# Reordering of the first up-projection factor products and of the activation sums that feed them

A Trainium2 kernel in Tile, reviewed for correctness before it was run.

## The reference

~~~python
import math
import jax, jax.numpy as jnp
from jax import lax
import numpy as np
D_MODEL = 2048
BATCH = 1
SEQ = 512
DEPTH = 1
CHUNK = 64
LEFT_CHUNKS = 8
BAND = LEFT_CHUNKS + 1
MIX_WIDTH = D_MODEL
ATTN_WIDTH = MIX_WIDTH // 2
POOL_WIDTH = MIX_WIDTH - ATTN_WIDTH
HEAD_DIM = 128
N_HEADS = ATTN_WIDTH // HEAD_DIM
REL_CLIP = 128
POOL_WINDOWS = (2, 4, 8, 16)
N_POOL_GROUPS = len(POOL_WINDOWS)
POOL_GROUP = POOL_WIDTH // N_POOL_GROUPS
IN_WIDTH = 3 * ATTN_WIDTH + POOL_WIDTH
D_FF = 5632
CONV_WIDTH = 3
NORM_EPS = 1e-6
kernel_name = "hybrid_chunked_attn_multiscale_pool_convffn"
def rms_norm(x, g):
    xf = x.astype(jnp.float32)
    y = xf * lax.rsqrt(jnp.mean(xf * xf, axis=-1, keepdims=True) + NORM_EPS)
    return (y * g.astype(jnp.float32)).astype(x.dtype)
def _band_bias_index():
    q_pos = np.arange(CHUNK) + LEFT_CHUNKS * CHUNK
    k_pos = np.arange(BAND * CHUNK)
    rel = np.clip(q_pos[:, None] - k_pos[None, :], -REL_CLIP, REL_CLIP)
    return (rel + REL_CLIP).astype(np.int32)
def chunked_attention(q, k, v, rel_bias):
    B, S, H, Dh = q.shape
    N = S // CHUNK
    qc = q.reshape(B, N, CHUNK, H, Dh)
    pad = ((0, 0), (LEFT_CHUNKS * CHUNK, 0), (0, 0), (0, 0))
    kc = jnp.pad(k, pad).reshape(B, N + LEFT_CHUNKS, CHUNK, H, Dh)
    vc = jnp.pad(v, pad).reshape(B, N + LEFT_CHUNKS, CHUNK, H, Dh)
    scale = 1.0 / math.sqrt(Dh)
    scores = jnp.concatenate(
        [jnp.einsum('bnqhd,bnkhd->bnhqk', qc, kc[:, j:j + N],
                    preferred_element_type=jnp.float32) for j in range(BAND)],
        axis=-1) * scale
    bias = rel_bias.astype(jnp.float32)[:, _band_bias_index()]
    scores = scores + bias[None, None]
    key_chunk = np.repeat(np.arange(BAND), CHUNK)
    valid = (jnp.arange(N)[:, None] + key_chunk[None, :]) >= LEFT_CHUNKS
    scores = jnp.where(valid[None, :, None, None, :], scores, jnp.float32(-1e30))
    probs = jax.nn.softmax(scores, axis=-1).astype(v.dtype)
    out = 0.0
    for j in range(BAND):
        out = out + jnp.einsum('bnhqk,bnkhd->bnqhd',
                               probs[..., j * CHUNK:(j + 1) * CHUNK], vc[:, j:j + N])
    return out.reshape(B, S, H, Dh)
def multiscale_pool(u, pool_w, pool_scale):
    B, S, _ = u.shape
    uf = u.astype(jnp.float32)
    cs = jnp.cumsum(uf, axis=1)
    pos_count = jnp.arange(1, S + 1, dtype=jnp.float32)
    groups = []
    for g, w in enumerate(POOL_WINDOWS):
        sl = slice(g * POOL_GROUP, (g + 1) * POOL_GROUP)
        csg = cs[..., sl]
        shifted = jnp.pad(csg, ((0, 0), (w, 0), (0, 0)))[:, :S]
        count = jnp.minimum(pos_count, jnp.float32(w))[None, :, None]
        groups.append((csg - shifted) / count - uf[..., sl])
    pooled = jnp.stack(groups, axis=2).astype(u.dtype)
    mixed = jnp.einsum('bsgc,gcd->bsgd', pooled, pool_w).reshape(B, S, POOL_WIDTH)
    return mixed * pool_scale
def causal_dwconv(u, conv_w, conv_b):
    S = u.shape[1]
    up = jnp.pad(u, ((0, 0), (CONV_WIDTH - 1, 0), (0, 0)))
    out = conv_b
    for t in range(CONV_WIDTH):
        out = out + up[:, t:t + S] * conv_w[t]
    return out
def setup_inputs(seed: int = 0) -> dict:
    key = jax.random.key(seed)
    ks = jax.random.split(key, 16)
    f32 = jnp.float32
    nrm = lambda k, shape, s: jax.random.normal(k, shape, f32) * s
    gain = lambda k, n: 1.0 + 0.02 * jax.random.normal(k, (DEPTH, n), f32)
    return {
        "x": nrm(ks[0], (BATCH, SEQ, D_MODEL), 1.0),
        "pre_mix_g": gain(ks[1], D_MODEL),
        "w_in": nrm(ks[2], (DEPTH, D_MODEL, IN_WIDTH), D_MODEL ** -0.5),
        "rel_bias": nrm(ks[3], (DEPTH, N_HEADS, 2 * REL_CLIP + 1), 0.1),
        "pool_w": nrm(ks[4], (DEPTH, N_POOL_GROUPS, POOL_GROUP, POOL_GROUP), POOL_GROUP ** -0.5),
        "pool_scale": gain(ks[5], POOL_WIDTH),
        "w_o": nrm(ks[6], (DEPTH, MIX_WIDTH, D_MODEL), MIX_WIDTH ** -0.5),
        "post_mix_g": gain(ks[7], D_MODEL),
        "pre_ffn_g": gain(ks[8], D_MODEL),
        "w_up": nrm(ks[9], (DEPTH, D_MODEL, 2 * D_FF), D_MODEL ** -0.5),
        "conv_w": nrm(ks[10], (DEPTH, CONV_WIDTH, 2 * D_FF), CONV_WIDTH ** -0.5),
        "conv_b": nrm(ks[11], (DEPTH, 2 * D_FF), 0.01),
        "w_down": nrm(ks[12], (DEPTH, D_FF, D_MODEL), D_FF ** -0.5),
        "post_ffn_g": gain(ks[13], D_MODEL),
    }
def reference(x, pre_mix_g, w_in, rel_bias, pool_w, pool_scale, w_o, post_mix_g,
              pre_ffn_g, w_up, conv_w, conv_b, w_down, post_ffn_g):
    B, S, _ = x.shape
    for l in range(DEPTH):
        h = rms_norm(x, pre_mix_g[l])
        z = h @ w_in[l]
        q = z[..., :ATTN_WIDTH].reshape(B, S, N_HEADS, HEAD_DIM)
        k = z[..., ATTN_WIDTH:2 * ATTN_WIDTH].reshape(B, S, N_HEADS, HEAD_DIM)
        v = z[..., 2 * ATTN_WIDTH:3 * ATTN_WIDTH].reshape(B, S, N_HEADS, HEAD_DIM)
        u = z[..., 3 * ATTN_WIDTH:]
        a = chunked_attention(q, k, v, rel_bias[l]).reshape(B, S, ATTN_WIDTH)
        p = multiscale_pool(u, pool_w[l], pool_scale[l])
        m = jnp.concatenate([a, p], axis=-1) @ w_o[l]
        x = x + rms_norm(m, post_mix_g[l])
        h = rms_norm(x, pre_ffn_g[l])
        up = causal_dwconv(h @ w_up[l], conv_w[l], conv_b[l])
        y = (jax.nn.gelu(up[..., :D_FF], approximate=True) * up[..., D_FF:]) @ w_down[l]
        x = x + rms_norm(y, post_ffn_g[l])
    return x
_drawn_inputs = setup_inputs
def setup_inputs(seed=0):
    import zlib
    import numpy as np
    out = dict(_drawn_inputs(seed))
    spreads = {}
    factors = {'pre_mix_g': 3.249,
     'rel_bias': 5.425,
     'pool_scale': 3.342,
     'post_mix_g': 3.428,
     'pre_ffn_g': 3.434,
     'conv_b': 6.831,
     'post_ffn_g': 4.813}
    for name, (base, spread) in spreads.items():
        noise = np.random.default_rng([zlib.crc32(name.encode()), seed]).standard_normal(out[name].shape)
        drawn = base * np.exp(spread * noise) if base else spread * noise
        out[name] = __import__('jax').numpy.asarray(drawn.astype(out[name].dtype))
    for name, factor in factors.items():
        out[name] = (out[name] * factor).astype(out[name].dtype)
    return out
~~~

## The kernel before

This version passed the check below.

Parts that the change does not touch are left out, as marked.

~~~python
import math
from contextlib import ExitStack, nullcontext
import concourse.bass as bass
import concourse.tile as tile
from concourse import mybir
from concourse._compat import with_exitstack
from concourse.masks import make_identity
F32 = mybir.dt.float32
F32R = mybir.dt.float32r
AF = mybir.ActivationFunctionType
ALU = mybir.AluOpType
AX = mybir.AxisListType
P = 128
S = 512
D = 2048
NT = S // P
KD = D // P
CHUNK = 64
HEADS = 8
DH = 128
ATTN = HEADS * DH
WINDOWS = (2, 4, 8, 16)
F = 5632
KF = F // P
EPS = 1e-6
WARM = 9
NU = KF // 2
PLAIN = 1
CU = 4
AHEAD = 3
SCALE = 1.0 / math.sqrt(DH)
PAD = 16
WIDE = S + 64
V_PREMIX = 0
V_PREFFN = V_PREMIX + KD
V_PSCALE = V_PREFFN + KD
V_CONV = V_PSCALE + 8
V_ALL = V_CONV + 4 * 2 * KF
# ... lines 39 to 42 left out
class Weights:
    def __init__(self, specs, load, made, ahead, raws):
        self.specs, self.load, self.made, self.ahead, self.tiles, self.used = specs, load, made, ahead, [], 0
        self.limit, self.raws, self.loaded = len(specs), raws, []
    def prefetch(self, n=None):
        self.prefetch_to(self.used + (self.ahead if n is None else n))
    def prefetch_to(self, upto):
        upto = min(self.limit, upto)
        while len(self.tiles) < upto:
            while len(self.loaded) < min(self.limit, len(self.tiles) + 1 + self.raws):
                self.loaded.append(self.load(*self.specs[len(self.loaded)]))
            self.tiles.append(self.made(*self.loaded[len(self.tiles)]))
    def get(self, name, ahead=None):
        assert self.specs[self.used][0] == name, (self.specs[self.used][0], name)
        self.used += 1
# ... lines 58 to 62 left out
def encoder_layer(ctx: ExitStack, tc: tile.TileContext, x, xT, vecs, rel, post_mix, post_ffn,
# ... lines 64 to 66 left out
    const = ctx.enter_context(tc.tile_pool(name="const", bufs=1))
    phase = ctx.enter_context(ExitStack())
    big = phase.enter_context(tc.tile_pool(name="big", bufs=1))
    mixing = ctx.enter_context(ExitStack())
    psum = ctx.enter_context(tc.tile_pool(name="psum", bufs=8, space=bass.MemoryType.PSUM))
    dram = ctx.enter_context(tc.tile_pool(name="dram", bufs=1, space=bass.MemoryType.DRAM))
    def place(pool, n):
        pool.tile([P, n // 4], F32, tag="place", bufs=1, name="place")
    place(const, 96)
    def bank(name):
        return psum.tile([P, 512], F32, tag="ps", name=name)
    def acc8(name, which, dt=F32):
        return acc.tile([P, 2048], dt, tag="acc" + which, bufs=2, name=name)
    def raw4(name):
        return big.tile([P, 1024], F32, tag="raw", bufs=5, name=name)
    def w4(name):
        return big.tile([P, 1024], F32R, tag="w4", bufs=8, name=name)
    vec = const.tile([P, V_ALL], F32, name="vec")
    nc.sync.dma_start(vec[:, :V_CONV], vecs[:, :V_CONV])
    ident = const.tile([P, P], F32, name="ident")
    make_identity(nc, ident)
    ones = const.tile([P, 1], F32, name="ones")
    nc.vector.memset(ones, 1.0)
    early = const.tile([P, P], F32, name="early")
    nc.vector.memset(early, 0.0)
    table = const.tile([P, 1], F32, name="table")
    nc.scalar.activation(table, ones, AF.Copy)
    mhalf = const.tile([P, NT], F32, name="mhalf")
# ... lines 95 to 109 left out
    def load_w(name, src, a, b):
# ... lines 111 to 115 left out
        return name, raw, n, a
    def round_w(name, raw, n, a):
        hi, lo = w4(name + "h"), w4(name + "l")
        split(hi[:, :n], lo[:, :n], raw[:, :n])
# ... lines 120 to 138 left out
    def new_pair(name, a, b):
        return big.tile([P, 2, a, b], F32R, tag="hT", bufs=4, name=name)
    AT = (1, 0), (2, 3)
    def new_gT():
        return [big.tile([P, 4, 4, S // 2], F32R, tag="hT", bufs=4, name=f"gT{i}") for i in range(4)]
# ... lines 144 to 171 left out
    VORDER = tuple(range(8)), (4, 5, 6, 7, 0, 1, 2, 3)
# ... lines 173 to 178 left out
    WO = 1, 2, 5, 3, 6, 7, 4
    wo_sum = {i: [dram.tile([P, 8, 512], F32, name=f"wt{i}{cc}") for cc in range(2)] for i in (5, 6, 7, 4)}
# ... lines 181 to 191 left out
    READY = (0, 1), (1, 1), (0, 2)
    ready_w = {at: [dram.tile([P, CU, S], F32, name=f"rw{at[0]}{at[1]}{p}") for p in "hl"] for at in READY}
    ready_parts = [(at, j) for at in READY for j in range(2)]
    specs = v_specs(0)
    FIRST_PART = len(specs)
# ... lines 197 to 213 left out
    first_sum = {i: [dram.tile([P, CU, S], F32, name=f"t{i}{cc}") for cc in range(2)] for i in (5, 7, 6, 4)}
    def sums_in_dram():
        def pace():
            v = const.tile([P, 1], F32, tag="pace", bufs=4, name="pace")
# ... lines 218 to 250 left out
    RR = const.tile([P, 2, S], F32, name="RR")
    R, ssum = RR[:, 0, :], RR[:, 1, :]
    rt = const.tile([P, NT], F32, name="rt")
    T = S // 2
    hsum, early_x, mixing_w = (ctx.enter_context(ExitStack()) for _ in range(3))
    place(hsum.enter_context(tc.tile_pool(name="place_ph", bufs=1, side="right")), 224)
    ph = hsum.enter_context(tc.tile_pool(name="ph", bufs=1, side="right", reuse_waits="tile"))
    px = early_x.enter_context(tc.tile_pool(name="px", bufs=1, reuse_waits="tile"))
    ms = {i: ph.tile([P, 8, 2, T], F32R, tag=f"s{i}", name=f"s{i}") for i in (5, 3, 6)}
    xt = {q: px.tile([P, 4, S], F32, tag=f"x{q}", name=f"xT{q}") for q in (2, 3, 0, 1)}
# ... lines 261 to 283 left out
    zqk = [dram.tile([P, 2, S], F32, name=f"zqk{h}") for h in range(HEADS)]
    vd = [dram.tile([P, NT, 512], F32, name=f"vd{i}") for i in range(2)]
    pooled = dram.tile([P, 6, S], F32, name="pooled")
# ... lines 287 to 308 left out
    def scaled(q):
        for kb in range(4 * q, 4 * q + 4):
            v = xt[q][:, kb % 4, :]
            with tc.issue_after(last_split):
                if kb == 8:
                    nc.scalar.activation(ssum, v, AF.Square)
                else:
                    sq = px.tile([P, S], F32, tag="sq", bufs=2, name="sq")
# ... lines 317 to 321 left out
    def x_sums():
        for i in range(2):
            yield from scaled(2 + i)
            yield from scaled(i)
            a11, a21, a12, a22 = (xt[2 * k + i][:, :, t * T:(t + 1) * T] for k in range(2) for t in range(2))
            def keep(n, v):
                split(*(ms[n][:, 4 * i:4 * i + 4, p, :] for p in range(2)), v)
            nc.vector.tensor_sub(a22, a22, a21)
# ... lines 330 to 337 left out
    class Pairs:
        RAW, AHEAD = 8, 4
# ... lines 340 to 347 left out
        def load(self, k, i):
            def raw(what, tile_, m, kh):
                load_w.last = nc.sync.dma_start(tile_, w_qk[k + 1, m, kh]).ins
                self.raw[k, what] = tile_
            if i == 1:
                raw("x", raw4("wx") if not k else p0.tile([P, 1024], F32, tag="wx", bufs=3, name="wx"), 0, 0)
# ... lines 354 to 356 left out
            elif i == 5:
                raw("y", raw4("wy") if k else p0.tile([P, 1024], F32, tag="wx", bufs=3, name="wy"), 1, 1)
# ... lines 359 to 375 left out
        def prefetch(self, n):
# ... lines 377 to 384 left out
            if over > 0:
                weights.prefetch_to(FIRST_PART + 1 + over)
        def get(self):
            while self.order[self.used][0] is None:
                self.used += 1
# ... lines 390 to 396 left out
    for n, _ in enumerate(v_steps(0, psv)):
# ... lines 398 to 401 left out
        if n == 9:
# ... lines 403 to 405 left out
            p0 = mixing_w.enter_context(tc.tile_pool(name="p0", bufs=1, reuse_waits="tile"))
# ... lines 407 to 409 left out
    def z_tile():
        return p0.tile([P, 2, S], F32, tag="z", bufs=2, name="z")
# ... lines 412 to 417 left out
    BANK = {1: "a", 6: "a", 7: "a", 4: "a", 5: "g", 3: "g", 2: "d"}
    FIRST = 1, 5, 2
    TURNED = 6, 7, 4
# ... lines 421 to 426 left out
    def qk_tile(tag, n, bufs=1):
        return p0.tile([P, n, 2, T], F32, tag=tag, bufs=bufs, name=tag)
# ... lines 429 to 462 left out
    def restore():
        for i in range(2):
            v = p0.tile([P, 1024], F32, tag="wx", bufs=3, name=f"xr{i}").rearrange("p (a b) -> p a b", a=4)
# ... lines 466 to 489 left out
    acc = mixing.enter_context(tc.tile_pool(name="acc", bufs=1, reuse_waits="tile"))
# ... lines 491 to 493 left out
    with tc.tile_pool(name="p1", bufs=2, reuse_waits="tile") as p1:
        def t512(tag, dt=F32, bufs=2):
            return p1.tile([P, S], dt, tag=tag, bufs=bufs, name=tag)
        recip = p1.tile([P, len(WINDOWS), PAD], F32, name="recip", bufs=1)
# ... lines 498 to 501 left out
        for tag, bufs in (("u", 1), ("us", 2)):
            p1.tile([P, WIDE], F32, tag=tag, bufs=bufs, name="place")
        t512("bias", bufs=2)
        for tag, dt in (("zq", F32), ("qkh", F32R), ("qkl", F32R)):
            p1.tile([P, 2, S], dt, tag=tag, bufs=1, name="place")
        pth = p1.tile([P, 1408], F32R, tag="pth", bufs=1, name="pth")
        ptl = p1.tile([P, 1408], F32R, tag="ptl", bufs=1, name="ptl")
        PT_AT, PT_Q = (0, 512, 896, 1152), (0, P, 2 * P, 2 * P)
# ... lines 510 to 527 left out
        def load_z(h):
            state["z", h] = p1.tile([P, 2, S], F32, tag="zq", bufs=1, name="zq")
            with tc.issue_after(load_w.last if h == 1 else restore.last):
                nc.sync.dma_start(state["z", h], zqk[h])
        def ready_head(h):
# ... lines 533 to 535 left out
            pair = [p1.tile([P, 2, S], F32R, tag="qk" + p, bufs=1, name="qk" + p) for p in "hl"]
# ... lines 537 to 549 left out
        def scores(h):
# ... lines 551 to 559 left out
            for t in range(NT):
                n, ps = (t + 1) * P, products[t]
                s = t512("s", bufs=4)
                nc.vector.scalar_tensor_tensor(s[:, :n], ps[:, :n], SCALE, bias[:, S - n:],
                                               op0=ALU.mult, op1=ALU.add)
                nm = p1.tile([P, 1], F32, tag="st", bufs=16, name="nm")
                nc.vector.tensor_reduce(nm, s[:, :n], axis=AX.X, op=ALU.max, negate=True)
                sm = p1.tile([P, 1], F32, tag="st", bufs=16, name="sm")
                nc.scalar.activation(s[:, :n], s[:, :n], AF.Exp, bias=nm, accum_out=sm)
                rs = p1.tile([P, 1], F32, tag="st", bufs=16, name="rs")
# ... lines 570 to 592 left out
        def pool_keep(g, j, ps):
            w = WINDOWS[g]
            u = p1.tile([P, WIDE], F32, tag="u", bufs=1, name="u")[:, :PAD + S]
# ... lines 596 to 598 left out
            while step < w:
                nxt = p1.tile([P, WIDE], F32, tag="us", bufs=2, name="us")[:, :PAD + S]
# ... lines 601 to 604 left out
            edge = p1.tile([P, PAD], F32, tag="uf", bufs=4, name="uf")
# ... lines 606 to 608 left out
            nc.vector.scalar_tensor_tensor(d[:, PAD:], cur[:, 2 * PAD:], 1.0 / w, u[:, 2 * PAD:],
                                           op0=ALU.mult, op1=ALU.subtract)
            hi, lo = t512(f"dh{j}", F32R, 1), t512(f"dl{j}", F32R, 1)
            split(hi, lo, d)
            state["pool", g, j] = hi, lo
        def pool_mix(g, keep_):
            w = weights.get(f"pm{g}")
            d = [state.pop(("pool", g, a)) for a in range(2)]
            for j in range(2):
# ... lines 618 to 687 left out
        def wo_left(name, k, t, tiles=None):
# ... lines 689 to 691 left out
            parts = tiles
            for i, v in enumerate(half(k, t)):
                split(*(w[:, 4 * i:4 * i + 4, :] for w in parts), v)
            return parts
        ready_tiles, step = {}, [0]
        def ready_step():
            n, step[0] = step[0], step[0] + 1
            for b, (at, j) in enumerate(ready_parts):
                begin = 5 * b
                if n == begin:
# ... lines 702 to 712 left out
        ONTO = 6, 3, 7, 4
        def wo_product(i, cc, left, between=None):
            at = 2 * cc + (4 if i in (2, 5, 3) else 0)
            ps = wo_banks[at:at + 2]
            for q in range(4):
                w = weights.get(f"wo{i}_{cc}_{q}")
                for j in range(2):
                    kb = 2 * q + j
# ... lines 721 to 727 left out
            return ps
        a11 = wo_left("a11", 0, 0)
        pool_keep(3, 1, u7)
        ps1 = [wo_product(1, cc, a11) for cc in range(2)]
        pool_mix(3, keep_mix)
        a12 = wo_left("a12", 1, 0)
    x2d = [dram.tile([P, D], F32, name=f"x2d{t}") for t in range(2, NT)]
    place(ctx.enter_context(tc.tile_pool(name="place", bufs=1, side="right")), 224)
    summed = ctx.enter_context(ExitStack())
    sums_pool = summed.enter_context(tc.tile_pool(name="ps", bufs=1, side="right", reuse_waits="tile"))
    p3 = mixing.enter_context(tc.tile_pool(name="p3", bufs=1, reuse_waits="tile"))
    def h8(n, name, dt=F32):
        return sums_pool.tile([P, 2048], dt, tag=f"h{n}", name=name)
    if True:
        y11, y12, y21, y22 = (h8(n, f"y{at}").rearrange("p (a b) -> p a b", a=2)
                              for n, at in enumerate((11, 12, 21, 22)))
        gain = h8(4, "gain")
        nc.sync.dma_start(gain, post_mix[None, :].to_broadcast([P, D]))
        small = p3.tile([P, 64], F32, name="small")
# ... lines 747 to 760 left out
        def square(v, total):
            junk = p3.tile([P, D // 2], F32, tag="junk", name="junk")
# ... lines 763 to 771 left out
        for cc in range(2):
            add_out(y11, cc, wo_product(2, cc, a12))
        for v, w in zip(half(0, 0), half(0, 1)):
            nc.vector.scalar_tensor_tensor(v, v, -1.0, w, op0=ALU.mult, op1=ALU.subtract)
        s2 = wo_left("s2", 0, 0)
        for t in range(2):
# ... lines 778 to 781 left out
        for v, w in zip(half(1, 0), half(0, 0)):
            nc.vector.scalar_tensor_tensor(v, v, -1.0, w, op0=ALU.mult, op1=ALU.subtract)
        s4 = wo_left("s4", 1, 0)
        for cc in range(2):
            copy_out(y12, cc, wo_product(3, cc, s4))
        for v, w in zip(half(0, 0), half(1, 1)):
            nc.vector.scalar_tensor_tensor(v, v, -1.0, w, op0=ALU.mult, op1=ALU.subtract)
        s3 = wo_left("s3", 0, 0)
        a22 = wo_left("a22", 1, 1, [acc8(f"a22{p}", "A", F32R).rearrange("p (a b) -> p a b", a=8) for p in "hl"])
        def finish(y, cc, ps, t0, l, at):
            add_out(y, cc, ps)
# ... lines 793 to 795 left out
        def norm(t0):
            r = rm[:, t0:t0 + 2, :]
            nc.vector.reduce_sum(r[:, :, 0], ssq[:, t0:t0 + 2, :], axis=AX.X)
            nc.vector.tensor_scalar(r[:, :, 0], r[:, :, 0], 1.0 / D, EPS, op0=ALU.mult, op1=ALU.add)
            nc.gpsimd.tensor_tensor(r[:, :, 0], r[:, :, 0], mhalf[:, :2], op=ALU.pow)
            nc.vector.tensor_scalar_mul(r[:, :, 1], r[:, :, 0], -1.0)
# ... lines 802 to 805 left out
        def x2(t0, y, l, cs):
            for t in range(2):
                v = xn[t0 + t][:, l * D // 2 + cs.start:l * D // 2 + cs.stop]
                nc.vector.scalar_tensor_tensor(v, y[:, t, cs], rm[:, t0 + t, l:l + 1], v, op0=ALU.mult, op1=ALU.add)
        def keep_x(t0, behind=None):
            for t in range(t0, t0 + 2):
# ... lines 812 to 815 left out
        def norm_x(t0):
            r = rn[:, t0:t0 + 2]
            nc.vector.reduce_sum(r, ssq2[:, t0:t0 + 2, :], axis=AX.X)
            nc.vector.tensor_scalar(r, r, 1.0 / D, EPS, op0=ALU.mult, op1=ALU.add)
            nc.gpsimd.tensor_tensor(r, r, mhalf[:, :2], op=ALU.pow)
        hn, wholes = {}, {}
        def quarter(k, t, i):
            return tuple(hT[2 * k + i][:, :, at, :] for at in AT[t])
        def turn_back(t0, pair, ps):
# ... lines 825 to 834 left out
            if pair % 2:
                i = pair // 2 % 2
                split(*quarter(pair // 4, t0 // 2, i), v[:, 4 * i:4 * i + 4, :])
        def whole_tile(v):
            return v.rearrange("p (a b) -> p a b", a=8)
# ... lines 840 to 850 left out
        for t in range(2):
            hn[t] = h8(t, f"hn{t}")
            for l in range(2):
                cs = slice(l * D // 2, (l + 1) * D // 2)
                nc.scalar.activation(hn[t][:, cs], xn[t][:, cs], AF.Copy, scale=rn[:, t:t + 1])
        wholes[0, 0] = whole_tile(h8(5, "a11"))
        for cc in range(2):
            add_out(y22, cc, wo_product(7, cc, s3))
        for t in range(2):
            square(y22[:, t, :], ssq[:, 2 + t, 0:1])
        scaled(y22, 1)
        wholes[1, 0] = whole_tile(acc8("a12", "B"))
        load_x(2, acc8("x2", "B"))
        def finish_last(cc, ps):
            g = gain[:, columns(cc)]
            for t in range(2):
                square(ps[t], ssq[:, 2 + t, 1 + cc:2 + cc])
                nc.vector.tensor_mul(y21[:, t, columns(cc)], ps[t], g)
        def first_half(q):
            for i in range(2):
                turn_back(0, (0, 1, 4, 5, 2, 3, 6, 7)[2 * q + i], wo_banks[4 + (2 * q + i) % 4])
        finish_last(0, wo_product(4, 0, a22, first_half))
        load_x(3, h8(0, "x3"))
        class Factors:
            RAW, AHEAD = 10, 4
            def __init__(self):
                n = 2 * NU - PLAIN
                self.alone, self.open = (1, 2, 3, n - 1), False
                place_of = {1: 0, 6: 8, 2: 2, 7: 10, 5: 4, 4: 12, 3: 6}
                begin = [(0, 1), (1, 1), (0, 2), (2, 1), (1, 2), (3, 1), (2, 2), (3, 2)]
                lone = {5: 0, 3: 2, 6: 4, 7: 6, 4: 8}
                end = [(n - 1, 5), (n - 2, 6), (n - 1, 3), (n - 1, 1), (n - 2, 7), (n - 1, 6), (n - 2, 4),
                       (n - 1, 7), (n - 1, 2), (n - 1, 4)]
                order = sorted([(1 if (k, i) == (1, 5) else 5 * k + at, k, i) for k in range(4) for i, at in lone.items()] +
                               [(18.5 + 7 * (k - 4) + at, k, i) for k in range(4, n) for i, at in place_of.items()])
                self.order = begin + [(k, i) for _, k, i in order if (k, i) not in begin + end] + end
                self.order[8:8] = [("w", q) for q in range(4 * PLAIN)]
                self.raw, self.made, self.loaded, self.used, self.early = {}, [], 0, 0, {}
            def block(self, k, m, kh):
                return w_up[(PLAIN + k) // 2, (PLAIN + k) % 2, m, kh]
            def load(self, k, i):
                def raw(what, tile_, m, kh):
                    nc.sync.dma_start(tile_, self.block(k, m, kh))
                    self.raw[k, what] = tile_
                if k == "w":
                    weights.loaded.append(weights.load(*specs[len(weights.loaded)]))
                    return
                if i == 1 and (k, "w") not in self.raw:
                    raw("w" if k in self.alone else "x", raw4("wx") if k < 4 else raw_x("wx"), 0, 0)
                elif i == 5 and k in self.alone[:3]:
                    raw("x", raw_x("wx"), 0, 0)
                    self.add(k, "x", 1, 0)
                elif i == 5 and k == self.alone[-1]:
                    raw("w", raw_x("wx"), 0, 0)
                    raw("x", raw_x("wx"), 1, 0)
                elif i == 3:
                    raw("y", raw4("wy"), 1, 1)
                elif i == 2:
                    raw("z", raw4("wz"), 0, 1)
            def add(self, k, what, m, kh):
                nc.gpsimd.dma_start(self.raw[k, what], self.block(k, m, kh), accum_op=ALU.add)
            def make(self, k, i):
                if k == "w":
                    weights.tiles.append(weights.made(*weights.loaded[len(weights.tiles)]))
                    self.made.append(None)
                elif (k, i) in self.early:
                    self.made.append(self.early.pop((k, i)))
                else:
                    self.made.append(self.parts(k, i))
            def parts(self, k, i):
                what = {1: "w" if k in self.alone else "x", 3: "y", 7: "y", 2: "z"}.get(i, "x")
                v = self.raw[k, what]
                if (k, i) == (self.alone[-1], 5):
                    nc.vector.tensor_add(v, v, self.raw[k, "w"])
                hi, lo = w4("wfh"), w4("wfl")
                split(hi, lo, v)
# ... lines 927 to 935 left out
            def prefetch(self, n):
                ahead = self.used + n + self.RAW - self.AHEAD
                ahead = ahead if self.open else min(ahead, 12)
                while self.loaded < min(len(self.order), ahead) and n > 0:
                    self.load(*self.order[self.loaded])
                    self.loaded += 1
                while len(self.made) < min(len(self.order), self.used + n):
                    self.make(*self.order[len(self.made)])
            def get(self):
                self.used += 1
                self.prefetch(0)
                self.prefetch(self.AHEAD if self.open else min(self.AHEAD - 1, 9 - self.used))
                v, self.made[self.used - 1] = self.made[self.used - 1], None
                return v
        factors = Factors()
        ps4 = wo_product(4, 1, a22, lambda q: factors.prefetch(q + 1))
        finish_last(1, ps4)
        norm(2)
# ... lines 954 to 965 left out
    NC = (NU - 2) // CU
    H, C = S // 2, D // 2
    gd = [[dram.tile([P, CU, 2, H], F32, name=f"gd{c}_{i}") for i in range(2)] for c in range(NC)]
    gd_last = [dram.tile([P, 2, S], F32, name=f"gd{u}") for u in (NU - 2, NU - 1)]
    sums = {n: dram.tile([2 * P, C], F32, name=f"sum{n}") for n in ("11", "12", "21", "22")}
    pr = None
    later, turns = {}, {}
    def right_tile(tag, name, dt=F32R):
        n = turns[tag] = turns.get(tag, -1) + 1
        if later and n % (2 + LATER[tag]) >= 2:
            return later[tag](name, dt)
        return pr.tile([P, CU, S], dt, tag=tag, bufs=2, name=name)
    LATER = {"raw1": 1, "wh": 2, "wl": 1}
    def raw1(name, dt=F32):
        return right_tile("raw1", name, dt)
    def right(c, cc):
# ... lines 982 to 987 left out
        b = {}
        order = yield
        while True:
            i = order
            if (c, (cc, i)) in ready_first:
                hi, lo = right_tile("wh", "bh"), right_tile("wl", "bl")
                for v, source in zip((hi, lo), ready_w[cc, i]):
                    with tc.issue_after(first_right.part) if first_right.part else nullcontext():
                        first_right.part = nc.gpsimd.dma_start(v, source.bitcast(F32R)).ins
                order = yield hi, lo
                continue
            if c == 0:
                v = first_right(cc, i, raw1 if (ORDER0.index((cc, i)) - len(ready_first)) % 5 < 3 else later["raw2"])
            else:
                for jl in {1: (11, 12), 6: (22,), 2: (21,)}.get(i, ()):
                    b[jl] = load(jl // 10 - 1, jl % 10 - 1)
                if i == 5:
# ... lines 1005 to 1013 left out
            split(hi, lo, v)
            order = yield hi, lo
    def first_right(cc, i, ring):
        v = ring(f"t{i}")
# ... lines 1018 to 1023 left out
    ORDER = 1, 5, 6, 3, 7, 2, 4
    ORDER0 = tuple((cc, i) for i in (1, 2, 5, 6, 3, 7, 4) for cc in range(2))
    CHAIN = {1: "a", 6: "a", 7: "a", 4: "a", 5: "g", 3: "g", 2: "d"}
    ENDS = {2: "11", 3: "12", 7: "22", 4: "21"}
# ... lines 1028 to 1074 left out
    if True:
        def taps(z, b, c):
            v = [col(V_CONV, 4 * b + i) for i in range(4)]
            nc.scalar.activation(c, z, AF.Identity, scale=v[2], bias=v[3])
            nc.vector.scalar_tensor_tensor(c[:, 1:], z[:, :S - 1], v[1], c[:, 1:], op0=ALU.mult, op1=ALU.add)
            nc.vector.scalar_tensor_tensor(c[:, 2:], z[:, :S - 2], v[0], c[:, 2:], op0=ALU.mult, op1=ALU.add)
        held = {}
        def holder(name):
# ... lines 1083 to 1112 left out
        def plain_z(ps):
            z = new_z()
            for j, sign in enumerate((1.0, -1.0)):
                nc.scalar.activation(z[:, j, :], ps[j], AF.Copy, scale=sign)
            return z
        T = S // 2
        hs = {}
        def h_factor(i, kb):
            if i in hs:
                return hs[i][kb // 4][:, kb % 4].rearrange("p a b -> p (a b)"), 0
            k, t = {1: (0, 0), 7: (0, 1), 2: (1, 0), 4: (1, 1)}[i]
            return hT[2 * k + kb // 4][:, kb % 4, 2 * t:2 * t + 2].rearrange("p a b -> p (a b)"), 1 - t
        def raw_x(name):
            n = raw_x.n = raw_x.n + 1
            return holder(("x01", "x23")[n // 2 % 2])[n % 2]
        raw_x.n = -1
        def h_sums():
            def keep(n, i, at, v):
                hs.setdefault(n, {})[i] = h8(at, f"h{n}{i}", F32R).rearrange("p (a b c) -> p a b c", a=4, b=2)
                split(*(hs[n][i][:, :, p, :] for p in range(2)), v)
            halves = [[wholes[k, t][:, 4 * i:4 * i + 4, :] for k in range(2) for t in range(2)] for i in range(2)]
            for i, (a11, a21, a12, a22) in enumerate(halves):
                nc.vector.tensor_sub(a22, a22, a21)
                keep(5, i, (1, 0)[i], a22)
                nc.vector.tensor_sub(a21, a11, a21)
            for i, (a11, a21, a12, a22) in enumerate(halves):
                nc.vector.scalar_tensor_tensor(a22, a22, -1.0, a11, op0=ALU.mult, op1=ALU.subtract)
                nc.vector.scalar_tensor_tensor(a12, a22, -1.0, a12, op0=ALU.mult, op1=ALU.subtract)
                keep(3, i, (3, 2)[i], a12)
            for i, (a11, a21, a12, a22) in enumerate(halves):
                keep(6, i, (4, 5)[i], a22)
            return [v[1] for v in halves]
        banks, gates = {}, {}
        zs = {}
        def pair_tile(tag, n, bufs=1):
            return p3.tile([P, n, 2, T], F32, tag=tag, bufs=bufs, name=tag)
        def wide(v):
            return v.rearrange("p a b c -> p (a b c)")
        def keep(k, i):
            if i == 1:
                banks[k, "d"] = bank(f"qd_{k}")
                keep.copied = nc.scalar.activation(banks[k, "d"], banks[k, "a"], AF.Copy).ins
            elif i == 2:
                v, d = first_parts[:, k % 4, :], banks.pop((k, "d"))
                zs[k, "1"] = v
                nc.scalar.activation(v, d[:, :T], AF.Copy)
                nc.vector.tensor_add(v, d[:, T:], v)
            elif i in (5, 3) and k < 4:
                return
            elif i == 5:
                zs[k, "5"] = raw_x("zb")[:, :S] if k == end else holder("m8")[1]
                nc.scalar.activation(zs[k, "5"], banks[k, "g"], AF.Copy)
            elif i == 6:
                m = raw_x("zm") if k == end else holder("m8")[2]
                zs[k, "m"] = m.rearrange("p (a b c) -> p a b c", a=2, b=2)
                v = wide(zs[k, "m"][:, :1])
                keep.copied = nc.scalar.activation(v, banks[k, "a"], AF.Copy).ins
                nc.vector.tensor_add(v, banks[k, "g"] if k < 4 else banks.pop((k, "g")), v)
                if k < 4:
                    nc.vector.tensor_add(v, banks.pop((k, "e")), v)
            elif i == 7:
                v = wide(zs[k, "m"][:, 1:])
                keep.copied = nc.scalar.activation(v, banks[k, "a"], AF.Copy).ins
                nc.vector.tensor_add(v, banks.pop((k, "g")) if k < 4 else zs.pop((k, "5")), v)
            elif i == 4:
# ... lines 1178 to 1192 left out
        def seven(k, i):
            w = factors.get()
            at = "e" if i == 3 and k < 4 else BANK[i]
            fresh = i in (1, 5) or at == "e"
# ... lines 1197 to 1205 left out
        first_parts = p3.tile([P, 4, T], F32, tag="junk", name="first_parts")
        end = factors.alone[-1]
        def start(k, i):
            seven(k, i)
            keep(k, i)
        def turn(*which):
            for pair in which:
                turn_back(2, pair, bank(f"xt{pair}"))
        for k, i in factors.order[:7]:
            start(k, i)
        turn(0, 1)
        behind_h = [(split.last, split.rest)]
        start(3, 2)
        turn(2, 3)
        behind_h.append((split.last, split.rest))
        factors.open = True
        turn(4, 5)
        ups = [bank(f"up0_{j}") for j in range(2)]
        for q in range(4):
            factors.used += 1
            factors.prefetch(0)
            with ExitStack() as behind_split:
                for ins in behind_h[q] if q < 2 else ():
                    behind_split.enter_context(tc.issue_after(ins))
                factors.prefetch((1, 2, 3, factors.AHEAD)[q])
            w = weights.get(f"w00_{q}", 0)
            for kb in range(4 * q, 4 * q + 4):
                for j in range(2):
                    mm3(ups[j], part(w, j, slice(kb % 4 * P, (kb % 4 + 1) * P)), g_both(hT, kb),
                        kb == 0, kb == KD - 1)
            more_sums(1)
            if not q:
                turn(6, 7)
            if q == 1:
                factors.early[0, 3] = factors.parts(0, 3)
                a21_11 = h_sums()
        first_z = plain_z(ups)
        rights, firsts = [right(0, cc) for cc in range(2)], []
        for r in rights:
            next(r)
        def next_first():
            cc, i = ORDER0[len(firsts)]
            r = rights[cc].send(i)
            firsts.append((firsts[0][0] if firsts else first_left(), r))
        for k, i in factors.order[8 + 4 * PLAIN:]:
            seven(k, i)
            keep(k, i)
            if (k, i) == (1, 5):
                for at in range(2):
                    split(*quarter(0, 1, at), a21_11[at])
            if (k, i) == (0, 6):
                with tc.issue_after(keep.copied):
                    gates[0] = gate(0, first_z)
            if (k, i) in ((2, 7), (5, 1)):
                u, z = zs.pop("late")
                with tc.issue_after(keep.copied):
                    gates[u] = gate(u, z)
            if (k, i) == (end, 6):
                summed.close()
                pr = ctx.enter_context(tc.tile_pool(name="pr", bufs=2, side="right", reuse_waits="tile"))
            if (k, i) == (end, 6):
                next_first()
            elif (k, i) == (end - 1, 4):
                next_first()
        for cc, (l, r) in enumerate(firsts):
            multiply(cc, 1, l, r)
    mixing.close()
    phase.close()
    with tc.tile_pool(name="p4", bufs=2, reuse_waits="tile") as p4:
        def ring(tag, shape, n):
            return lambda name, dt=F32: p4.tile([P, *shape], dt, tag=tag, bufs=n, name=name)
        raw2 = later["raw2"] = ring("raw2", (CU, S), 2)
        half_g = ring("g", (CU, 2, H), 2)
        slot_h, slot_l = ring("ah", (CU, H), 8), ring("al", (CU, H), 8)
        scratch = ring("scratch", (CU, H), 1)
        product_part = later["part"] = ring("part", (2, S), 5)
        for tag, n in LATER.items():
            later[tag] = ring(tag, (CU, S), n)
        for r in (product_part, later["wh"], half_g, later["raw1"], raw2, later["wl"], scratch, slot_h, slot_l):
# ... lines 1285 to 1288 left out
        def left(c):
# ... lines 1290 to 1293 left out
            i = yield
            a11, a12 = load(0)
            v = {1: a11, 2: a12}
            while True:
                if 7 not in v and (c or i not in (1, 2)):
                    a21, a22 = load(1)
                    s = scratch("s")
                    v.update({5: s, 7: a21, 6: s, 3: s, 4: a22})
                if i == 5:
                    nc.vector.tensor_sub(s, a22, a21)
                if i == 6:
                    nc.vector.scalar_tensor_tensor(s, s, -1.0, a11, op0=ALU.mult, op1=ALU.subtract)
                if i == 3:
                    nc.vector.scalar_tensor_tensor(s, a12, -1.0, s, op0=ALU.mult, op1=ALU.subtract)
                if i == 7:
                    nc.vector.tensor_sub(a21, a11, a21)
                hi, lo = slot_h("ah", F32R), slot_l("al", F32R)
                split(hi, lo, v[i])
                i = yield hi, lo
        def factors():
            for c in range(NC):
                ls, made = left(c), {}
                next(ls)
                rs = rights
                if c:
                    rs = [right(c, cc) for cc in range(2)]
                    for r in rs:
                        next(r)
                order = [(cc, i) for cc in range(2) for i in ORDER]
                for cc, i in order if c else ORDER0[2:]:
                    with ExitStack() as behind:
                        if c == 0 and ((cc, i) == (1, 2) or i in (5, 6)):
                            for ins in first_split:
                                behind.enter_context(tc.issue_after(ins))
                        r = rs[cc].send(i)
                    if i not in made:
                        made[i] = ls.send(i)
                        if (c, i) == (0, 2):
                            first_split = split.last, split.rest
                    yield c, cc, i, made[i], r
        ready = []
        def next_product():
# ... lines 1336 to 1365 left out
        while ready:
            next_product()
        for k, (cb, i) in enumerate((cb, i) for cb in range(1, 4) for i in range(2)):
            ws[i, cb] = last_w(i, cb, right_tile(("raw1", "wh", "wl", "wh", "wl", "wh")[k], "wb"))
        def row(ring_, name):
# ... lines 1371 to 1376 left out
        y = [ring_(f"y{t}").rearrange("p a b -> p (a b)") if t < 2 else
             ring_(f"y{t}").rearrange("p a b c -> p (a b c)") for t, ring_ in enumerate((raw2, raw2, half_g, half_g))]
        def last_block(ps, i, t, cols):
            cb = cols.start // 512
# ... lines 1381 to 1388 left out
        def piece(tag, bufs, n=S):
            return p4.tile([P, n], F32, tag=tag, bufs=bufs, name=tag)
        parts, scaled, ssqs, befores = [[] for _ in range(NT)], [[] for _ in range(NT)], {}, {}
        def last(t, cols):
# ... lines 1393 to 1411 left out
            if cols.stop < D and blocks(t)[n + 1].stop == D:
                befores[t] = piece("s3", 3, 1)
                nc.vector.reduce_sum(befores[t], ssq[:, :n + 1], axis=AX.X)
                nc.vector.tensor_scalar(befores[t], befores[t], 1.0 / D, EPS, op0=ALU.mult, op1=ALU.add)
            if cols.stop < D:
                return
            r = piece("s1", 3, 1)
            nc.vector.scalar_tensor_tensor(r, ssq[:, n:n + 1], 1.0 / D, befores[t], op0=ALU.mult, op1=ALU.add)
            nc.gpsimd.tensor_tensor(r, r, mhalf[:, :1], op=ALU.pow)
            if t < 2:
# ... lines 1422 to 1425 left out
                return
            for cols, vg in sorted(parts[t], key=lambda p: p[0].start - p[0].stop):
                res = x2_last[t - 2][cols.start // 1024][:, cols.start % 1024:(cols.stop - 1) % 1024 + 1]
                nc.vector.scalar_tensor_tensor(res, vg, r, res, op0=ALU.mult, op1=ALU.add)
                nc.sync.dma_start(out[t * P:(t + 1) * P, cols], res)
        for n in ("11", "12", "21", "22"):
# ... lines 1432 to 1451 left out
def kernel(x, pre_mix_g, w_in, rel_bias, pool_w, pool_scale, w_o, post_mix_g,
# ... lines 1453 to 1480 left out
    for name, a in ins.items():
        a = np.ascontiguousarray(a)
        arrays[f"in_{name}"] = a
        aps.append(nc.dram_tensor(f"in_{name}", a.shape, mybir.dt.from_np(a.dtype), kind="ExternalInput").ap())
    out = nc.dram_tensor("out_0", (S, D), F32, kind="ExternalOutput").ap()
# ... lines 1486 to 1490 left out
~~~

## The change

The change moves product `(2, 5)` directly behind `(0, 5)` and `(1, 5)`, so that the tensor engine has another product that needs only the first activation sum while the later sums are still being made. `h_sums` now makes sums 5 and 6 of each half in one pass. It then writes the replaced quarter of `hT` itself and splits sum 3 last, so the separate split after `(1, 5)` in the product loop is no longer needed. The arithmetic stays the same; only the order of work changes.

~~~diff
--- before.py
+++ after.py
@@ -880,13 +880,14 @@
                 begin = [(0, 1), (1, 1), (0, 2), (2, 1), (1, 2), (3, 1), (2, 2), (3, 2)]
                 lone = {5: 0, 3: 2, 6: 4, 7: 6, 4: 8}
                 end = [(n - 1, 5), (n - 2, 6), (n - 1, 3), (n - 1, 1), (n - 2, 7), (n - 1, 6), (n - 2, 4),
                        (n - 1, 7), (n - 1, 2), (n - 1, 4)]
-                order = sorted([(1 if (k, i) == (1, 5) else 5 * k + at, k, i) for k in range(4) for i, at in lone.items()] +
+                order = sorted([({(1, 5): 1, (2, 5): 1.5}.get((k, i), 5 * k + at), k, i) for k in range(4) for i, at in lone.items()] +
                                [(18.5 + 7 * (k - 4) + at, k, i) for k in range(4, n) for i, at in place_of.items()])
                 self.order = begin + [(k, i) for _, k, i in order if (k, i) not in begin + end] + end
                 self.order[8:8] = [("w", q) for q in range(4 * PLAIN)]
-                self.raw, self.made, self.loaded, self.used, self.early = {}, [], 0, 0, {}
+                self.raw, self.made, self.loaded, self.used = {}, [], 0, 0
+                self.early = {}
             def block(self, k, m, kh):
                 return w_up[(PLAIN + k) // 2, (PLAIN + k) % 2, m, kh]
             def load(self, k, i):
                 def raw(what, tile_, m, kh):
@@ -1134,15 +1135,16 @@
             for i, (a11, a21, a12, a22) in enumerate(halves):
                 nc.vector.tensor_sub(a22, a22, a21)
                 keep(5, i, (1, 0)[i], a22)
                 nc.vector.tensor_sub(a21, a11, a21)
+                nc.vector.scalar_tensor_tensor(a22, a22, -1.0, a11, op0=ALU.mult, op1=ALU.subtract)
+                keep(6, i, (4, 5)[i], a22)
             for i, (a11, a21, a12, a22) in enumerate(halves):
-                nc.vector.scalar_tensor_tensor(a22, a22, -1.0, a11, op0=ALU.mult, op1=ALU.subtract)
                 nc.vector.scalar_tensor_tensor(a12, a22, -1.0, a12, op0=ALU.mult, op1=ALU.subtract)
-                keep(3, i, (3, 2)[i], a12)
-            for i, (a11, a21, a12, a22) in enumerate(halves):
-                keep(6, i, (4, 5)[i], a22)
-            return [v[1] for v in halves]
+            for i in range(2):
+                split(*quarter(0, 1, i), halves[i][1])
+            for i in range(2):
+                keep(3, i, (3, 2)[i], halves[i][2])
         banks, gates = {}, {}
         zs = {}
         def pair_tile(tag, n, bufs=1):
             return p3.tile([P, n, 2, T], F32, tag=tag, bufs=bufs, name=tag)
@@ -1237,9 +1239,9 @@
             if not q:
                 turn(6, 7)
             if q == 1:
                 factors.early[0, 3] = factors.parts(0, 3)
-                a21_11 = h_sums()
+                h_sums()
         first_z = plain_z(ups)
         rights, firsts = [right(0, cc) for cc in range(2)], []
         for r in rights:
             next(r)
@@ -1249,11 +1251,8 @@
             firsts.append((firsts[0][0] if firsts else first_left(), r))
         for k, i in factors.order[8 + 4 * PLAIN:]:
             seven(k, i)
             keep(k, i)
-            if (k, i) == (1, 5):
-                for at in range(2):
-                    split(*quarter(0, 1, at), a21_11[at])
             if (k, i) == (0, 6):
                 with tc.issue_after(keep.copied):
                     gates[0] = gate(0, first_z)
             if (k, i) in ((2, 7), (5, 1)):
~~~

## The check

The check is the build for the chip, then a run in the instruction-level simulator with its race detector on. The run must end, and the outputs must be finite and agree with the reference within bounds. The ways it can end:

A. it passes
B. a data race: two accesses to the same memory (SBUF, PSUM or DRAM) that nothing orders, a PSUM bank conflict among them
C. a semaphore race: a wait that different increments can meet, or an increment or clear that is not ordered with a wait and can change what the wait sees
D. deadlock or hang: instructions wait on each other for ever, whether the build finds the cycle, the simulator stops, or the run times out
E. NaN or inf turns up in an output or on the way
F. wrong values: finite, but they differ from the reference by more than the check allows
G. a read of memory that was never written or still holds another tile's data, or an access out of bounds
H. the build refuses the kernel: no space, an operand or instruction that the hardware rules do not allow, or a check of the builder such as low-precision accumulation
I. the chip stops the program with an error

## The review, before the run

**Early overwrite of `hT` (highest risk).** `split(*quarter(0, 1, i), halves[i][1])` now runs inside `h_sums()`, at `q == 1`. It writes indices 2 and 3 of `hT[0]` and `hT[1]`.
- The plain product still needs the original values there. It reads `g_both(hT, kb)` for `kb` in `4*q..4*q+3`, which by the `2*k + i` layout is `hT[q]`.
- `hT[0]` is read at q=0 and `hT[1]` at q=1, and `h_sums()` is traced after the q=1 matmuls. Trips 2 and 3 read only `hT[2]` and `hT[3]`.
- Among the seven products, only i=7 maps to (0, 1) in `h_factor`, and it wants the new value. Products 1 and 2, already issued, use (0, 0) and (1, 0).
- Tile orders the write behind the earlier reads.

**Arithmetic in `h_sums`.** The per-half order is a22-=a21, keep 5, a21=a11-a21, a22=-a22-a11, keep 6. Then a12=-a22-a12 follows and is kept as 3. Each operand has the same value as before. `halves[i][1]` is a21 and `halves[i][2]` is a12. `split` leaves its source intact, since the old code already reused a22 after keep 5.

**`h` slots, one buffer each.** Keep 6 with i=1 writes tag h5, which holds a11 (`whole_tile(h8(5, "a11"))`). The last a11 read is the `scalar_tensor_tensor` directly before it, so the release can happen. a21 and a22 cannot sit in the slots being overwritten, or the old order would already have deadlocked. a12 is in `acc` "B". h2 and h3 are simply taken later.

**Order and loads.** After `begin` and four "w" entries, indices 12 to 15 are now (0,5), (1,5), (2,5), (0,3).
- At q=0, `used`=9 and `prefetch(1)` loads below 9+1+10-4=16. Index 15 is therefore loaded, and `factors.parts(0, 3)` at q=1 finds its "y".
- Index 14 is loaded in the same call. `raw_x` still goes k=1 to `x01[0]`, k=2 to `x01[1]`, k=3 to `x23[0]`. Of these, only the load time of `x01[1]` changes, and the add follows its load.
- The order (2,5), (2,3), (2,6), (2,7), (2,4) still holds. The "late" gates still follow (1,4) and (3,4).

**`w4`, 8 buffers, four pairs.** The allocation order is w3, early (0,3), (0,5), (1,5), (2,5). The fifth pair waits for w3, whose matmuls do not depend on it. Before the change, (0,6) waited in the same place. From then on each new pair waits only for a product that is already made.

**PSUM, 8 banks (tightest count).** After `begin`, a0 to a3 are live. During `turn(6, 7)`, `ups` and two transpose banks make 8.
- `plain_z` frees `ups`. Then g0, g1, g2 and e0 bring the count to exactly 8 at (0,3); it was 7 before.
- `keep(0, 6)` pops e0 and `keep(0, 7)` pops g0, and neither product takes a fresh bank. e1 at (1,3) therefore has a slot.
- Later counts fall: 6 after (0,4), 4 after (1,7), 3 after (2,6).
- If the unshown `gate` took banks, one is free at (0,6) and (0,7) frees another without depending on it.

**Written bits.** The d banks are seeded by a ScalarE copy and then accumulated. As the Trainium skill's PSUM page says, ScalarE writes do not set the bits, so the bank's history matters. The d banks in `begin` are untouched by this change. At (0,3) all eight banks hold product accumulators that open a fresh group, so d4 onwards is no worse off than before.

**Rest.** No tile shapes, dtypes or pool sizes change. The removed return value has no other shown user. `quarter` and `split` are in scope. The sort keys are valid and unique.

The place that deserves the least trust is the full set of eight banks around (0,3) and (0,6), because `gate` and the end of `keep` are not shown.

A 0.91, B 0.01, C 0.01, D 0.04, E 0.005, F 0.015, G 0.005, H 0.004, I 0.001.

Forecast: A.

## The result

The version passed the check.

## An earlier try

An earlier version of this change deadlocked:

~~~text
DeadlockException: Deadlock detected!
Tile x23_5753 (needed by I-5754, InstDMACopy from kernel.py::899) is waiting for a slot of tag 'accB' of pool 'acc' (bufs=2); all of that tag's slots are held by a12_5003, x01_5497.
Tile wz_5916 (needed by I-5917, InstDMACopy from kernel.py::899) is waiting for a slot of tag 'raw' of pool 'big' (bufs=5); all of that tag's slots are held by wx_5150, wy_5500, wy_5547, wy_5646, wy_5810.
Tile h30_5593 (needed by I-5594, InstActivation from kernel.py::109) is waiting for a slot of tag 'h3' of pool 'ps' (bufs=1); all of that tag's slots are held by a22_5257.
Tile h31_5602 (needed by I-5603, InstActivation from kernel.py::109) is waiting for a slot of tag 'h2' of pool 'ps' (bufs=1); all of that tag's slots are held by a21_5256.
If the tiles on a line above must be live at the same time, raise bufs= for their tag or give some of them another tag.
  line 1497, in kernel: with tile.TileContext(nc) as tc:
~~~

From that version to this one:

~~~diff
--- before.py
+++ after.py
@@ -1,11 +1,11 @@
 import math
-from contextlib import ExitStack, contextmanager, nullcontext
+from contextlib import ExitStack, nullcontext
 import concourse.bass as bass
 import concourse.tile as tile
 from concourse import mybir
 from concourse._compat import with_exitstack
 from concourse.masks import make_identity
 F32 = mybir.dt.float32
 F32R = mybir.dt.float32r
 AF = mybir.ActivationFunctionType
 ALU = mybir.AluOpType
@@ -71,24 +71,18 @@
     psum = ctx.enter_context(tc.tile_pool(name="psum", bufs=8, space=bass.MemoryType.PSUM))
     dram = ctx.enter_context(tc.tile_pool(name="dram", bufs=1, space=bass.MemoryType.DRAM))
     def place(pool, n):
         pool.tile([P, n // 4], F32, tag="place", bufs=1, name="place")
     place(const, 96)
     def bank(name):
         return psum.tile([P, 512], F32, tag="ps", name=name)
     def acc8(name, which, dt=F32):
         return acc.tile([P, 2048], dt, tag="acc" + which, bufs=2, name=name)
-    @contextmanager
-    def behind_all(instructions):
-        with ExitStack() as stack:
-            for ins in instructions:
-                stack.enter_context(tc.issue_after(ins))
-            yield
     def raw4(name):
         return big.tile([P, 1024], F32, tag="raw", bufs=5, name=name)
     def w4(name):
         return big.tile([P, 1024], F32R, tag="w4", bufs=8, name=name)
     vec = const.tile([P, V_ALL], F32, name="vec")
     nc.sync.dma_start(vec[:, :V_CONV], vecs[:, :V_CONV])
     ident = const.tile([P, P], F32, name="ident")
     make_identity(nc, ident)
     ones = const.tile([P, 1], F32, name="ones")
@@ -881,23 +875,24 @@
             RAW, AHEAD = 10, 4
             def __init__(self):
                 n = 2 * NU - PLAIN
                 self.alone, self.open = (1, 2, 3, n - 1), False
                 place_of = {1: 0, 6: 8, 2: 2, 7: 10, 5: 4, 4: 12, 3: 6}
                 begin = [(0, 1), (1, 1), (0, 2), (2, 1), (1, 2), (3, 1), (2, 2), (3, 2)]
                 lone = {5: 0, 3: 2, 6: 4, 7: 6, 4: 8}
                 end = [(n - 1, 5), (n - 2, 6), (n - 1, 3), (n - 1, 1), (n - 2, 7), (n - 1, 6), (n - 2, 4),
                        (n - 1, 7), (n - 1, 2), (n - 1, 4)]
-                order = sorted([({(1, 5): 1, (2, 5): 12.5}.get((k, i), 5 * k + at), k, i) for k in range(4) for i, at in lone.items()] +
+                order = sorted([({(1, 5): 1, (2, 5): 1.5}.get((k, i), 5 * k + at), k, i) for k in range(4) for i, at in lone.items()] +
                                [(18.5 + 7 * (k - 4) + at, k, i) for k in range(4, n) for i, at in place_of.items()])
                 self.order = begin + [(k, i) for _, k, i in order if (k, i) not in begin + end] + end
                 self.order[8:8] = [("w", q) for q in range(4 * PLAIN)]
-                self.raw, self.made, self.loaded, self.used, self.early, self.behind = {}, [], 0, 0, {}, {}
+                self.raw, self.made, self.loaded, self.used = {}, [], 0, 0
+                self.early = {}
             def block(self, k, m, kh):
                 return w_up[(PLAIN + k) // 2, (PLAIN + k) % 2, m, kh]
             def load(self, k, i):
                 def raw(what, tile_, m, kh):
                     nc.sync.dma_start(tile_, self.block(k, m, kh))
                     self.raw[k, what] = tile_
                 if k == "w":
                     weights.loaded.append(weights.load(*specs[len(weights.loaded)]))
                     return
@@ -916,20 +911,19 @@
             def add(self, k, what, m, kh):
                 nc.gpsimd.dma_start(self.raw[k, what], self.block(k, m, kh), accum_op=ALU.add)
             def make(self, k, i):
                 if k == "w":
                     weights.tiles.append(weights.made(*weights.loaded[len(weights.tiles)]))
                     self.made.append(None)
                 elif (k, i) in self.early:
                     self.made.append(self.early.pop((k, i)))
                 else:
-                    with behind_all(self.behind.get((k, i), ())):
-                        self.made.append(self.parts(k, i))
+                    self.made.append(self.parts(k, i))
             def parts(self, k, i):
                 what = {1: "w" if k in self.alone else "x", 3: "y", 7: "y", 2: "z"}.get(i, "x")
                 v = self.raw[k, what]
                 if (k, i) == (self.alone[-1], 5):
                     nc.vector.tensor_add(v, v, self.raw[k, "w"])
                 hi, lo = w4("wfh"), w4("wfl")
                 split(hi, lo, v)
                 if i == 1 and k not in self.alone:
                     self.add(k, "x", 1, 0)
@@ -1135,28 +1129,27 @@
         raw_x.n = -1
         def h_sums():
             def keep(n, i, at, v):
                 hs.setdefault(n, {})[i] = h8(at, f"h{n}{i}", F32R).rearrange("p (a b c) -> p a b c", a=4, b=2)
                 split(*(hs[n][i][:, :, p, :] for p in range(2)), v)
             halves = [[wholes[k, t][:, 4 * i:4 * i + 4, :] for k in range(2) for t in range(2)] for i in range(2)]
             for i, (a11, a21, a12, a22) in enumerate(halves):
                 nc.vector.tensor_sub(a22, a22, a21)
                 keep(5, i, (1, 0)[i], a22)
+                nc.vector.tensor_sub(a21, a11, a21)
                 nc.vector.scalar_tensor_tensor(a22, a22, -1.0, a11, op0=ALU.mult, op1=ALU.subtract)
+                keep(6, i, (4, 5)[i], a22)
+            for i, (a11, a21, a12, a22) in enumerate(halves):
                 nc.vector.scalar_tensor_tensor(a12, a22, -1.0, a12, op0=ALU.mult, op1=ALU.subtract)
-                keep(3, i, (3, 2)[i], a12)
-            behind_h.append((split.last, split.rest))
-            factors.behind[0, 6] = behind_h[-1]
-            with behind_all(behind_h[-1]):
-                for i, (a11, a21, a12, a22) in enumerate(halves):
-                    keep(6, i, (4, 5)[i], a22)
-            behind_h.append((split.last, split.rest))
-            return halves
+            for i in range(2):
+                split(*quarter(0, 1, i), halves[i][1])
+            for i in range(2):
+                keep(3, i, (3, 2)[i], halves[i][2])
         banks, gates = {}, {}
         zs = {}
         def pair_tile(tag, n, bufs=1):
             return p3.tile([P, n, 2, T], F32, tag=tag, bufs=bufs, name=tag)
         def wide(v):
             return v.rearrange("p a b c -> p (a b c)")
         def keep(k, i):
             if i == 1:
                 banks[k, "d"] = bank(f"qd_{k}")
@@ -1228,48 +1221,43 @@
         turn(2, 3)
         behind_h.append((split.last, split.rest))
         factors.open = True
         turn(4, 5)
         ups = [bank(f"up0_{j}") for j in range(2)]
         for q in range(4):
             factors.used += 1
             factors.prefetch(0)
             with ExitStack() as behind_split:
-                if q < 2:
-                    behind_split.enter_context(behind_all(behind_h[q]))
+                for ins in behind_h[q] if q < 2 else ():
+                    behind_split.enter_context(tc.issue_after(ins))
                 factors.prefetch((1, 2, 3, factors.AHEAD)[q])
             w = weights.get(f"w00_{q}", 0)
             for kb in range(4 * q, 4 * q + 4):
                 for j in range(2):
                     mm3(ups[j], part(w, j, slice(kb % 4 * P, (kb % 4 + 1) * P)), g_both(hT, kb),
                         kb == 0, kb == KD - 1)
             more_sums(1)
             if not q:
                 turn(6, 7)
             if q == 1:
                 factors.early[0, 3] = factors.parts(0, 3)
-                halves = h_sums()
+                h_sums()
         first_z = plain_z(ups)
         rights, firsts = [right(0, cc) for cc in range(2)], []
         for r in rights:
             next(r)
         def next_first():
             cc, i = ORDER0[len(firsts)]
             r = rights[cc].send(i)
             firsts.append((firsts[0][0] if firsts else first_left(), r))
         for k, i in factors.order[8 + 4 * PLAIN:]:
             seven(k, i)
             keep(k, i)
-            if (k, i) == (1, 5):
-                with behind_all(behind_h[-1]):
-                    for at, (a11, a21, a12, a22) in enumerate(halves):
-                        nc.vector.tensor_sub(a21, a11, a21)
-                        split(*quarter(0, 1, at), a21)
             if (k, i) == (0, 6):
                 with tc.issue_after(keep.copied):
                     gates[0] = gate(0, first_z)
             if (k, i) in ((2, 7), (5, 1)):
                 u, z = zs.pop("late")
                 with tc.issue_after(keep.copied):
                     gates[u] = gate(u, z)
             if (k, i) == (end, 6):
                 summed.close()
~~~

## Which parts matter

Each of these was run through the same check:

- the change without its part at lines 884 to 884 (from `order = sorted([(1 if (k, i) == (1, 5) else 5 * k + at, k, i) for k in`) of the kernel before: passed the check
- the change without its part at lines 888 to 888 (from `self.raw, self.made, self.loaded, self.used, self.early = {}, [], 0, 0`) of the kernel before: passed the check
- the change without its part at lines 1138 to 1144 (from `for i, (a11, a21, a12, a22) in enumerate(halves):`) of the kernel before: gave wrong values ("output 0 (1, 512, 2048): relative error 7.503e-01 (under 2e-2 is asked for); farthest at (0, 316, 735): 9.657955169677734 for -23.862424850463867")

## Why

The pass rests on slot release, an overwrite of live data, and three counts.

**Slots h2 and h3.** `keep(3, i, (3, 2)[i], ...)` asks for h3 and then h2, one buffer each. The earlier try's message shows who held them: h30 waits for h3, held by a22, and h31 waits for h2, held by a21. The lines that place a21 and a22 are left out, but neither printed diff touches them.

In that try, code order was keep 5, keep 3, keep 6, and after product `(1, 5)` the a21 subtraction and split.
- Waiter h30 comes first in code. Holder a22 had a later reader, keep 6, which `behind_all(behind_h[-1])` put behind keep 3's splits.
- h31 waited for a21. Its last readers were the later subtraction and split, put behind keep 6's splits.
- So keep 3 waited for readers that were themselves tied behind keep 3.
- The x23 line follows: a12 holds an accB slot, and keep 3 is its last reader.

The kernel before also traced keep 3 ahead of keep 6, yet passed. It had no such edges, so keep 6, in tags h4 and h5, and the split of a21 after `(1, 5)` could be scheduled first.

This version drops the edges and also turns the code order round. The last read of a22 is `nc.vector.scalar_tensor_tensor(a12, a22, -1.0, a12, ...)`, finished for both halves. The last read of a21 is `split(*quarter(0, 1, i), halves[i][1])`. Both precede keep 3, so its slots wait only for earlier code. Keep 3 ahead of keep 6 without edges need not deadlock: the kernel before passed, and the run without the part at lines 1138 to 1144, read as the old body restored, got as far as its outputs in that order, though there with no split of a21 into `hT` at all. That order with the split kept in this version is not run.

**Slot h5.** `keep(6, 1, 5)` takes the slot of a11. The last a11 read is the `scalar_tensor_tensor` on the line before it, in the second trip.

**The quarter of `hT`.** Product 7 reads `hT` at `(0, 1)` and must find a11 - a21 there. The old split after `(1, 5)` is gone, so only the split inside `h_sums` writes it. The run without the part at lines 1138 to 1144 shows the cost: relative error 7.503e-01 and no other complaint. Read as the old body restored, `h_sums()` returns a21 and nobody writes it to `hT`.

The write must also not come too early. The plain product reads quarters 0 and 1 of `hT` at q = 0 and 1, taking `g_both(hT, kb)` to read `hT[kb // 4]`. `h_sums()` is traced after the q = 1 matmuls, so the overwrite is ordered behind them. A call at q = 0 would have put it before the reads of `hT[1]` (not run).

**Moving `(2, 5)`.** The run without this part passed, so neither order is needed for correctness. The counts hold in the new order:
- Banks: a0 to a3, g0 to g2 and e0 make exactly eight at `(0, 3)`. `keep(0, 6)` pops e0. A fourth early product 5 would ask for a ninth (not run).
- Loads: `(0, 3)` is now index 15 of `factors.order`. `prefetch(1)` at q = 0 loads all below 16, and q = 1 all below 18, before `factors.parts(0, 3)`.
- `w4`: the pairs w3, `(0, 3)`, `(0, 5)`, `(1, 5)` fill the four places. `(2, 5)` takes w3's, freed by the q = 3 matmuls, which do not need it.

The part at line 888 only splits an assignment.

**Not settled.** The earlier try also differed in the place of `(2, 5)` (12.5) and in its edge on factor `(0, 6)`; no run removes the edges alone. No run separates the early split of a21 from the early keep 6. `gate` and the end of `keep` are not shown.

## On a chip

The d banks are seeded by `nc.scalar.activation(banks[k, "d"], banks[k, "a"], AF.Copy)` and then accumulated onto. By the Trainium skill's "PSUM — Partial Sum Buffer", such a write does not set the written bits, so the chip's result depends on which matmuls used that bank last. The simulator follows those bits, but no chip run is shown; whether the new order saves time is also not shown.

## The review in hindsight

The forecast was right. The step that decided the numbers was tracing `split(*quarter(0, 1, i), halves[i][1])` against the plain product: `hT[0]` and `hT[1]` are read at q = 0 and 1, and only product 7 wants the new value. The bank, load and `w4` counts also stand.

One step was false: "a21 and a22 cannot sit in the slots being overwritten, or the old order would already have deadlocked". The earlier try's message puts a22 in h3 and a21 in h2, exactly the slots that keep 3 takes. The old order could survive because keep 6 and the later split of a21 need neither slot and could be scheduled ahead of the waiting keep 3, so a pass of the old code proves nothing about who holds those slots. The placing lines were left out, so not knowing the slots is no fault. The suspicion could still have been closed from the new code alone: the last reads of a22 and a21 both come before keep 3, whichever of h2 and h3 they hold.

The review named the banks as the place of least trust. The real hazard of this area, by the earlier try, was h2 and h3.

## What to carry to other kernels

When a new tile takes the single slot of an older one, find the older tile's last reader and put it ahead of the new tile's first write in the code. If it stands later, the build may still pass by reordering, but an added `issue_after` edge that ties the reader behind the new write closes a cycle. When a returned value's use is moved into the function that made it, check that the write still happens once, after the last read of the old data and before the first read of the new: a dropped write here gave only wrong numbers.
